# A change to a kernel

A Trainium2 kernel in raw Bass for eight cores. Each change is traced through the code before it is run; then its result is given, and at the end why.

## The inputs

From the reference program:

~~~python
D_MODEL = 1024
BATCH = 16
SEQ = 4096
DEPTH = 1
GRID_W = 64
CTX_LEN = 256
POOL_WIDTH = 512
POOL_WINDOWS = (2, 4, 8, 16)
POOL_GROUPS = len(POOL_WINDOWS)
POOL_GC = POOL_WIDTH // POOL_GROUPS
N_HEADS = 16
N_KV_HEADS = 4
GROUP = N_HEADS // N_KV_HEADS
HEAD_DIM = 64
ATTN_WIDTH = N_HEADS * HEAD_DIM
KV_WIDTH = N_KV_HEADS * HEAD_DIM
WINDOW = 128
Q_BLOCK = 128
ROPE_BASE = 10000.0
ROPE_AXIS_DIM = HEAD_DIM // 2
EPS = 1e-6
NEG_INF = -1e30
SPLITS = (POOL_WIDTH, POOL_WIDTH, ATTN_WIDTH, KV_WIDTH, KV_WIDTH, ATTN_WIDTH, 2 * D_MODEL)
IN_WIDTH = POOL_WIDTH * 2 + ATTN_WIDTH * 2 + KV_WIDTH * 2 + 2 * D_MODEL
K_OFF = 2 * POOL_WIDTH + ATTN_WIDTH
V_OFF = K_OFF + KV_WIDTH
kernel_name = "hybrid_pool_window_gqa_dit_block"
def setup_inputs(seed: int = 0) -> dict:
    key = jax.random.key(seed)
    ks = jax.random.split(key, 16)
    f32 = jnp.float32
    nrm = lambda k, shp, s: jax.random.normal(k, shp, f32) * s
    return {
        "x": nrm(ks[0], (BATCH, SEQ, D_MODEL), 1.0),
        "c": nrm(ks[1], (BATCH, D_MODEL), 1.0),
        "ctx": nrm(ks[2], (BATCH, CTX_LEN, D_MODEL), 1.0),
        "c_ctx": nrm(ks[3], (D_MODEL,), 1.0),
        "w_mod": nrm(ks[4], (DEPTH, D_MODEL, 3 * D_MODEL), 0.5 * D_MODEL ** -0.5),
        "b_mod": nrm(ks[5], (DEPTH, 3 * D_MODEL), 0.02),
        "norm_pre_g": 1.0 + nrm(ks[6], (DEPTH, D_MODEL), 0.05),
        "norm_post_g": 1.0 + nrm(ks[7], (DEPTH, D_MODEL), 0.05),
        "w_in": nrm(ks[8], (DEPTH, D_MODEL, IN_WIDTH), D_MODEL ** -0.5),
        "pool_w": nrm(ks[9], (DEPTH, POOL_GROUPS, POOL_GC, POOL_GC), POOL_GC ** -0.5),
        "pool_scale": 0.5 + nrm(ks[10], (DEPTH, POOL_WIDTH), 0.1),
        "sink": nrm(ks[11], (DEPTH, N_HEADS), 0.5),
        "w_branch_a": nrm(ks[12], (DEPTH, POOL_WIDTH, D_MODEL), POOL_WIDTH ** -0.5),
        "w_branch_b": nrm(ks[13], (DEPTH, ATTN_WIDTH, D_MODEL), ATTN_WIDTH ** -0.5),
        "w_out": nrm(ks[14], (DEPTH, D_MODEL, D_MODEL), D_MODEL ** -0.5),
    }
~~~

## The kernel

This version passes the check below. Parts that the changes do not touch are left out, as marked.

~~~python
import numpy as np
from contextlib import ExitStack
import concourse.bass as bass
import concourse.mybir as mybir
from concourse.ap import AP
from concourse.bass_utils import run_bass_kernel_spmd
F32 = mybir.dt.float32
BF16 = mybir.dt.bfloat16
AF = mybir.ActivationFunctionType
ALU = mybir.AluOpType
D = 1024
NCORES = 8
BPC = 2
CTX = 256
EPS = 1e-6
BIG = 3.0e38
NWB = 11
POOL_WINDOWS = (2, 4, 8, 16)
ENGINES = ("pe", "act", "dve", "pool", "sp")
class Buf:
    __slots__ = ("name", "last_w", "readers", "excl", "touch")
    def __init__(self, name, excl=False):
        self.name = name
        self.last_w = None
        self.readers = []
        self.touch = 0
        self.excl = excl
class Tracker:
    def __init__(self):
        self.ops = {e: [] for e in ENGINES}
        self.count = {}
        self.known = {e: {} for e in ENGINES}
        self.snap = {}
        self.opn = 0
    def _need(self, eng, ev, waits):
# ... lines 36 to 42 left out
        if val > self.count.get(key, 0):
            raise RuntimeError(f"pending event {ev} needed by {eng}")
        waits[key] = max(waits.get(key, 0), val)
    def _apply_waits(self, eng, waits):
        kn = self.known[eng]
        for key, val in waits.items():
# ... lines 49 to 51 left out
            if sn:
                for k2, v2 in sn.items():
                    if kn.get(k2, 0) < v2:
                        kn[k2] = v2
    def emit(self, eng, fn, reads=(), writes=(), inc=True, dma_sem=None):
        waits = {}
        self.opn += 1
# ... lines 59 to 87 left out
        for b in writes:
            b.last_w = ev
            b.readers = []
        self.ops[eng].append((sorted(waits.items()), fn, incspec))
        return ev
    def barrier(self):
        allv = dict(self.count)
        for eng in ENGINES:
# ... lines 96 to 102 left out
            if waits:
                self.ops[eng].append((sorted(waits.items()), None, None))
    def final_wait(self, eng, keys):
        waits = {k: self.count[k] for k in keys if self.count.get(k, 0) > 0}
        self._apply_waits(eng, waits)
        self.ops[eng].append((sorted(waits.items()), None, None))
    def replay_engine(self, eng, eobj, sems):
        for waits, fn, incspec in self.ops[eng]:
            for key, val in waits:
                eobj.wait_ge(sems[key], val)
            if fn is None:
                continue
            ins = fn(eobj)
            if incspec is not None:
                ins.then_inc(sems[incspec[0]], incspec[1])
def rope_tables(L):
    nt = L // 128
    t = np.arange(L)
    freqs = (10000.0 ** (-np.arange(16, dtype=np.float64) / 16.0)).astype(np.float32)
    out = np.zeros((128, 2, L), np.float64)
    for a, pos in enumerate((t // 64, t % 64)):
        ang = (freqs[:, None] * pos.astype(np.float32)[None, :]).astype(np.float32).astype(np.float64)
        for g in range(4):
            out[32 * g + 16 * a:32 * g + 16 * a + 16, 0] = np.cos(ang)
            out[32 * g + 16 * a:32 * g + 16 * a + 16, 1] = np.sin(ang)
    return np.ascontiguousarray(out.reshape(128, 2, nt, 128).transpose(2, 0, 1, 3).reshape(nt, 128, 256).astype(np.float32))
def edge_tables():
    out = np.ones((2, 4, 8), np.float64)
    for g, w in enumerate(POOL_WINDOWS):
        h = w // 2
        for c in range(8):
            if c < h:
                out[0, g, c] = w / (c + h)
            back = 8 - c
            if back < h:
                out[1, g, c] = w / (back + h)
    return np.ascontiguousarray(np.broadcast_to(out.reshape(1, 64), (128, 64)).astype(np.float32))
def mask_tables():
    kk = np.arange(128)[:, None]
    qq = np.arange(128)[None, :]
    m = np.zeros((128, 2, 128), np.float32)
    m[:, 0, :] = np.where(qq <= kk, BIG, 0.0)
    m[:, 1, :] = np.where(kk <= qq, BIG, 0.0)
    return m.reshape(128, 256)
def build_program(L, STOP=0):
    NT = L // 128
    nc = bass.Bass("TRN2", target_bir_lowering=False, dynamic_dma_scratch_size=2048)
    def din(name, shape):
        return nc.dram_tensor(name, list(shape), F32, kind="ExternalInput").ap()
    x_d = din("x", [BPC, L, D])
    ctx_d = din("ctx", [BPC, CTX, D])
    cT_d = din("cT", [128, 32])
    win_d = din("w_in", [NWB, 128, 4096])
    wa_d = din("w_a", [128, 4096])
    wb_d = din("w_b", [128, 8192])
    wout_d = din("w_o", [128, 8192])
    poolw_d = din("pool_w", [128, 512])
    wmod_d = din("w_mod", [6, 128, 4096])
    bmodT_d = din("b_modT", [128, 24])
# ... lines 162 to 165 left out
    sink_d = din("sink", [1, 16])
    rope_d = din("rope", [NT, 128, 256])
    wxa_d = din("w_xaT", [128, 4096])
    edge_d = din("edge", [128, 64])
    mask_d = din("mask", [128, 256])
    y_d = nc.dram_tensor("y", [BPC, L, D], F32, kind="ExternalOutput").ap()
    ggs_d = nc.dram_tensor("gg_scr", [BPC, D], F32, kind="ExternalOutput").ap()
    tr = Tracker()
    E = tr.emit
    es = ExitStack()
    semkeys = list(ENGINES)
    def pstep(t):
        return t[:].ap[0][0]
    def view(t, off, dims):
        a = t[:]
        return AP(a.tensor, a.offset + off, [[a.ap[0][0], 128]] + [list(d) for d in dims])
    def pview(t, p0, pn, off, dims):
        a = t[p0:p0 + pn]
        return AP(a.tensor, a.offset + off, [[a.ap[0][0], pn]] + [list(d) for d in dims])
    with es:
        def view2(t):
            a = t[:].bitcast(BF16)
            return AP(a.tensor, a.offset, [list(a.ap[0]), [1024, 8], [1, 1024]])
        def sb(name, shape, dt, stack=es):
            return stack.enter_context(nc.sbuf_tensor("s_" + name, list(shape), dt))
        W = sb("W", [128, NWB, 8, 512], BF16)
        Wa = sb("Wa", [128, 4, D], BF16)
        wmf = [sb(f"wmf{i}", [128, 8, 512], F32) for i in range(2)]
        Wb, Wo = [view2(t) for t in wmf]
        ident = sb("ident", [128, 128], BF16)
        ident4 = sb("ident4", [4, 4], F32)
        edge = sb("edge", [128, 2, 4, 8], F32)
        maskb = sb("maskb", [128, 2, 128], BF16)
        mh = sb("mh", [128, 1], F32)
        gs = sb("gs", [128, 32], F32)
        sh = sb("sh", [128, 32], F32)
        gg = sb("gg", [128, D], F32)
        esink = sb("esink", [128, 16], F32)
        NR = 4
        NH = 4
        NS = 4
        kTc = [sb(f"kTc{i}", [128, 2, CTX], BF16) for i in range(2)]
        vc = [sb(f"vc{i}", [128, 2, 4, 66], BF16) for i in range(2)]
        xs_ = [sb(f"xt{i}", [128, D], F32) for i in range(2)]
        xr = sb("xr", [128, D], F32)
        ropet = sb("ropet", [128, 2, 128], F32)
        xsb = sb("xsb", [128, D], BF16)
        hT = [sb(f"hT{i}", [128, 8, 128], BF16) for i in range(NH)]
        qT = [sb(f"qT{i}", [128, 2, 4, 128], BF16) for i in range(2)]
        scr = [sb(f"scr{i}", [128, 512], F32) for i in range(NS)]
        ub = sb("ub", [128, 512], F32)
        kT = [sb(f"kT{i}", [128, 2, 128], BF16) for i in range(NR)]
        Vr = [sb(f"Vr{i}", [128, 4, 66], BF16) for i in range(NR)]
        XW = NR * 128 + 16
        xp = sb("xp", [128, 4, XW], BF16)
        sA = sb("sA", [128, 4, 142], F32)
        sB = sb("sB", [128, 3, 140], F32)
        ttmp = sb("ttmp", [128, 512], BF16)
        Gb = sb("Gb", [128, D], BF16)
        Ga = sb("Ga", [128, 512], BF16)
        Tm = [sb(f"Tm{i}", [128, 512], BF16) for i in range(2)]
        PT = sb("PT", [128, 5, 4, 512], BF16)
        ya = sb("ya", [128, 512], BF16)
        yb = sb("yb", [128, D], BF16)
        hTc = AP(yb[:].tensor, yb[:].offset, [list(yb[:].ap[0]), [128, 8], [1, 128]])
        ybT = sb("ybT", [128, 8, 128], BF16)
        mg = sb("mg", [128, D], BF16)
        mgT = sb("mgT", [128, 8, 128], BF16)
        small = sb("small", [128, 48], F32)
        NPB = 8
        pbank = [es.enter_context(nc.psum_tensor(f"pb{i}", [128, 512], F32)) for i in range(NPB)]
        pbuf = [Buf(f"pb{i}", excl=True) for i in range(NPB)]
        def _lru(bufs):
            i = min(range(len(bufs)), key=lambda j: bufs[j].touch)
            tr.opn += 1
            bufs[i].touch = tr.opn
            return i
        def next_bank():
            i = _lru(pbuf)
            return pbank[i], pbuf[i]
        B = {}
        def bf(name):
            if name not in B:
                B[name] = Buf(name)
            return B[name]
        dma_sems = []
        def dsem(name):
            if name not in dma_sems:
                dma_sems.append(name)
            return name
        E("pool", lambda e: e.memset(mh[:], -0.5), writes=[bf("mh")])
        def ld(dst_ap, src_ap, bname):
            s_ = dsem("d_" + bname)
            E("sp", lambda e: e.dma_start(out=dst_ap, in_=src_ap), writes=[bf(bname)], dma_sem=s_)
        tmp_off = [0]
        def early(n):
            a = tmp_off[0]
            tmp_off[0] += n
            return xr[:, a:a + n]
# ... lines 265 to 270 left out
        EARLY = [bf(n) for n in ("sinkb", "cT", "sc", "mT", "bmodT", "gpreT", "grow0")]
        def make_ident(t, n, nm):
            E("pool", lambda e: e.memset(t[:], 0.0), writes=[bf(nm)])
            E("pool", lambda e: e.affine_select(out=t[:], in_=t[:], pattern=[[-1, n]], compare_op=ALU.not_equal,
                                                fill=1.0, base=0, channel_multiplier=1),
              reads=[bf(nm)], writes=[bf(nm)])
        make_ident(ident4, 4, "ident4")
        make_ident(ident, 128, "ident")
        def f32_blocks(t, off):
            a = t[:].bitcast(F32)
            return AP(a.tensor, a.offset + off, [list(a.ap[0]), [1, 4096]])
        def f32_at(t, off, k, n):
            a = t[:].bitcast(F32)
            return AP(a.tensor, a.offset + off + k * 512, [list(a.ap[0]), [1, n]])
        wm_home = {0: (wmf[0], None), 1: (wmf[1], None), 2: (W, 7), 3: (W, 9), 4: (wmf[0], None), 5: (wmf[1], None)}
        def wm_bufs(blk):
            return [bf(f"wmf{blk % 2}")] if wm_home[blk][1] is None else [bf(f"W{wm_home[blk][1] + i}") for i in range(2)]
        def wm_rhs(blk, k):
            t, b0 = wm_home[blk]
            return t[:, k, :] if b0 is None else f32_at(t, b0 * 2048, k, 512)
        def load_wmod(blk, q):
            t, b0 = wm_home[blk]
            dst = view(t, 0, [[1, 4096]]) if b0 is None else f32_blocks(t, b0 * 2048)
            E(q, lambda e: e.dma_start(out=dst, in_=wmod_d[blk]), writes=wm_bufs(blk), dma_sem=dsem(f"d_wm{blk}"))
        def load_cast(dst, src, bname, reads=(), also=()):
            E("pool", lambda e: e.dma_start(out=dst, in_=src), reads=reads, writes=[bf(bname)] + list(also), dma_sem=dsem("d_c" + bname))
        def load_w(blk, reads=()):
            load_cast(view(W, blk * 4096, [[1, 4096]]), win_d[blk], f"W{blk}", reads=reads)
        def flat2(t):
            a = t[:].bitcast(BF16)
            return AP(a.tensor, a.offset, [list(a.ap[0]), [1, 8192]])
        def mod_mm(blk):
            pg, pgb = next_bank()
            for k in range(8):
                E("pe", lambda e, k=k: e.matmul(out=pg[0:4, :], lhsT=sc[:, k * 4:(k + 1) * 4], rhs=wm_rhs(blk, k),
                                                start=(k == 0), stop=(k == 7)),
                  reads=wm_bufs(blk) + [bf("sc")], writes=[pgb], inc=(k == 7))
            return pg, pgb
        def mod_row(blk, pg, pgb):
            mr, mrb = scr[blk % 2][0:4, :], bf(f"scr{blk % 2}")
            E("dve", lambda e: e.tensor_copy(out=mr, in_=pg[0:4, :]), reads=[pgb], writes=[mrb])
# ... lines 312 to 339 left out
        def mod_end():
            E("dve", lambda e: e.tensor_copy(out=sh[:], in_=mT[:, 0:32]), reads=[bf("mT")], writes=[bf("sh")])
            E("dve", lambda e: e.scalar_tensor_tensor(out=view(gs, 0, [[4, 8], [1, 4]]), in0=view(mT, 32, [[4, 8], [1, 4]]), scalar=1.0,
                                                      in1=view(gpreT, 0, [[1, 8], [0, 4]]), op0=ALU.add, op1=ALU.mult),
              reads=[bf("mT"), bf("gpreT")], writes=[bf("gs")])
            E("dve", lambda e: e.tensor_scalar_mul(out=gs[:], in0=gs[:], scalar1=32.0), reads=[bf("gs")], writes=[bf("gs")])
        def weights_a():
            load_w(0, reads=[bf("W7")])
            load_cast(view(PT, 0, [[1, 4096]]), wxa_d, "wxaT")
            load_w(2)
            load_w(3)
        def weights_b():
            load_wmod(4, "pool")
            load_wmod(5, "pool")
            load_w(4)
            load_w(5)
            load_w(6)
            load_cast(view(maskb, 0, [[1, 256]]), mask_d, "maskb")
        def weights_c():
            load_w(7)
            load_cast(view(Wa, 0, [[1, 4096]]), wa_d, "Wa", also=[bf("st2"), bf("st3")])
            load_w(8)
        def weights_d():
            load_cast(flat2(wmf[0]), wb_d, "wmf0")
            load_w(9)
            load_w(10)
            load_cast(flat2(wmf[1]), wout_d, "wmf1")
        def load_gg(b):
            E("sp", lambda e: e.dma_start(out=gg[:], in_=ggs_d[b:b + 1, :].partition_broadcast(128)),
              reads=[bf("ggs0"), bf("ggs1")], writes=[bf("gg")], dma_sem=dsem("d_gg"))
        TT = BPC * NT
# ... lines 371 to 373 left out
        def next_scr():
            j = scr_n[0] % NS
            scr_n[0] += 1
            return scr[j], bf(f"scr{j}")
        def make_wp():
            for g in range(4):
                E("dve", lambda e, g=g: e.scalar_tensor_tensor(out=mg[:, g * 128:(g + 1) * 128], in0=scr[3][:, g * 128:(g + 1) * 128],
                                                               scalar=-1.0 / POOL_WINDOWS[g], in1=scr[2][:, g * 128:(g + 1) * 128],
                                                               op0=ALU.mult, op1=ALU.mult),
                  reads=[bf("scr2"), bf("scr3")], writes=[bf("Wp")])
        def fold_pool():
            for k in range(8):
                pb, pbb = next_bank()
                for g in range(4):
                    E("pe", lambda e, k=k, g=g, pb=pb: e.matmul(out=pb[:, g * 128:(g + 1) * 128], lhsT=view(PT, g * 1024 + k * 128, [[1, 128]]),
                                                                rhs=mg[:, g * 128:(g + 1) * 128], start=True, stop=True),
                      reads=[bf("wxaT"), bf("Wp")], writes=[pbb], inc=(g == 3))
                if k % 2 == 0:
                    E("act", lambda e, k=k, pb=pb: e.activation(out=W[:, 1, k, :], in_=pb[:, :], func=AF.Copy), reads=[pbb], writes=[bf("W1")])
                else:
                    E("dve", lambda e, k=k, pb=pb: e.tensor_copy(out=W[:, 1, k, :], in_=pb[:, :]), reads=[pbb], writes=[bf("W1b")])
        for j in range(NR):
            E("pool", lambda e, j=j: e.memset(Vr[j][:, :, 64:66], 1.0), writes=[bf(f"Vr{j}")])
        for j in range(BPC):
            E("pool", lambda e, j=j: e.memset(vc[j % 2][:, :, :, 64:66], 1.0), writes=[bf(f"vc{j % 2}_0"), bf(f"vc{j % 2}_1")])
        loads_n = [0]
        norms_n = [0]
        def load_item(kind, j):
            slot = loads_n[0] % 2
            loads_n[0] += 1
            src = ctx_d[j // 2, (j % 2) * 128:(j % 2 + 1) * 128, :] if kind == "ctx" else x_d[j // NT, (j % NT) * 128:(j % NT + 1) * 128, :]
            E("sp", lambda e: e.dma_start(out=xs_[slot][:], in_=src), writes=[bf(f"xt{slot}")], dma_sem=dsem(f"d_x{slot}"))
        def load_rope(t):
            E("sp", lambda e: e.dma_start(out=view(ropet, 0, [[1, 256]]), in_=rope_d[t % NT]), writes=[bf("ropet")], dma_sem=dsem("d_rope"))
        def norm_src():
            slot = norms_n[0] % 2
            return xs_[slot][:], bf(f"xt{slot}")
        def norm_sq(src=None):
            xt, xb = src or norm_src()
            E("act", lambda e: e.activation(out=xsb[:], in_=xt, func=AF.Square, accum_out=small[:, 0:1]),
              reads=[xb], writes=[bf("xsb"), bf("ss")])
        def norm_rs():
            E("dve", lambda e: e.tensor_scalar_add(out=small[:, 1:2], in0=small[:, 0:1], scalar1=c_eps1), reads=[bf("ss")], writes=[bf("ssb")])
            E("pool", lambda e: e.tensor_tensor(out=small[:, 2:3], in0=small[:, 1:2], in1=mh[:], op=ALU.pow),
              reads=[bf("ssb"), bf("mh")], writes=[bf("rstd")])
        def norm_sc(src=None):
            xt, xb = src or norm_src()
            if src is None:
                norms_n[0] += 1
            E("act", lambda e: e.activation(out=xsb[:], in_=xt, func=AF.Copy, scale=small[:, 2:3]),
              reads=[xb, bf("rstd")], writes=[bf("xsb")])
        def norm_front(src=None):
            norm_sq(src)
            norm_rs()
            norm_sc(src)
        STAGE = [(PT, 2048, "st0"), (PT, 3072, "st1"), (Wa, 0, "st2"), (Wa, 1024, "st3")]
        def staged(i):
            t, off, nm = STAGE[i]
            a = t[:].bitcast(F32)
            return AP(a.tensor, a.offset + off, [list(a.ap[0]), [1, D]]), bf(nm)
        def load_staged(i, src, reads=()):
            dst, b_ = staged(i)
            E("sp", lambda e: e.dma_start(out=dst, in_=src), reads=reads, writes=[b_], dma_sem=dsem(f"d_st{i}"))
        def yb_bufs(k):
            return [bf(f"yb{k // 2}_{2 * (k % 2) + r}") for r in range(2)]
        FRONT = 3
        ALL_YB = [b for k in range(8) for b in yb_bufs(k)]
        def turn(dst, src, rd, wr, sem):
            E("sp", lambda e: e.dma_start(out=dst, in_=src, transpose=True), reads=rd, writes=wr, dma_sem=dsem(sem))
        def turn_pe(src, rds, ks=range(8)):
            pb, pbb = next_bank()
            tp = pb[:].bitcast(BF16)
            for k in ks:
                E("pe", lambda e, k=k: e.transpose(out=tp[:, k * 128:(k + 1) * 128], in_=src[:, k * 128:(k + 1) * 128], identity=ident[:]),
                  reads=rds[k] + [bf("ident")], writes=[pbb], inc=(k == ks[-1]))
            return tp, pbb
        def norm_mod(dst, nm, j, src=None, srcb=None, also=False, ks=range(8)):
            for k in ks:
                E("dve", lambda e, k=k: e.tensor_scalar(out=dst[:, k, :], in0=(dst[:, k, :] if src is None else src[:, k * 128:(k + 1) * 128]),
                                                        scalar1=gs[:, k * 4 + j:k * 4 + j + 1], scalar2=sh[:, k * 4 + j:k * 4 + j + 1],
                                                        op0=ALU.mult, op1=ALU.add),
                  reads=[bf(f"{nm}_{k}") if src is None else srcb, bf("gs"), bf("sh")], writes=[bf(f"{nm}_{k}")] + (also(k) if also else []))
        def turn_lat(t):
            if t > FRONT:
                turn(hT[t % NH][:], xsb[:], [bf("xsb")], [bf(f"hT{t % NH}_{k}") for k in range(8)], f"d_thT{t % NH}")
# ... lines 459 to 466 left out
        CT = [(hTc, "hTc"), (ybT[:], "ybTc")]
        def ct_also(j, k=None):
            if j:
                return [bf("ybT")]
            return ALL_YB if k is None else yb_bufs(k)
        def turn_front(dst, names, also=()):
            tp, tpb = turn_pe(xsb, [[bf("xsb")]] * 8)
            flat = AP(dst.tensor, dst.offset, [list(dst.ap[0]), [1, D]])
            E("act", lambda e: e.activation(out=flat, in_=tp, func=AF.Copy), reads=[tpb], writes=[bf(n) for n in names] + list(also))
        def turn_ctx(j):
            h, hn = CT[j]
            turn_front(h, [f"{hn}_{k}" for k in range(8)], ct_also(j))
        def mod_ctx(j):
            h, hn = CT[j]
            norm_mod(h, hn, 2, also=lambda k: ct_also(j, k))
        def tok_cols(pb, pbb, h, hn, wblk, c0, n, last=True, also=()):
            for k in range(8):
                E("pe", lambda e, k=k: e.matmul(out=pb[:, c0:c0 + n], lhsT=h[:, k, :], rhs=W[:, wblk, k, c0:c0 + n],
                                                start=(k == 0), stop=(k == 7)),
                  reads=[bf(f"{hn}_{k}"), bf(f"W{wblk}")] + list(also), writes=[pbb], inc=(k == 7 and last))
        def feat_cols(pb, pbb, h, hn, wblk, nch=4, last=True, also=()):
            for c in range(nch):
                for k in range(8):
                    E("pe", lambda e, c=c, k=k: e.matmul(out=pb[:, c * 128:(c + 1) * 128], lhsT=W[:, wblk, k, c * 128:(c + 1) * 128], rhs=h[:, k, :],
                                                         start=(k == 0), stop=(k == 7)),
                      reads=[bf(f"{hn}_{k}"), bf(f"W{wblk}")] + list(also), writes=[pbb], inc=(k == 7 and c == nch - 1 and last))
        def tok_block(t, wblk):
            pb, pbb = next_bank()
            tok_cols(pb, pbb, hT[t % NH], f"hT{t % NH}", wblk, 0, 512)
            return pb, pbb
        def feat_block(t, wblk, also=()):
            pb, pbb = next_bank()
            feat_cols(pb, pbb, hT[t % NH], f"hT{t % NH}", wblk, also=also)
            return pb, pbb
        def kv_mm(h, hn, also=()):
            pb, pbb = next_bank()
            feat_cols(pb, pbb, h, hn, 0, nch=2, last=False)
            tok_cols(pb, pbb, h, hn, 0, 256, 256, also=also)
            return pb, pbb
        def P_kv(t):
            pb, pbb = kv_mm(hT[t % NH], f"hT{t % NH}")
            r = t % NR
            rp, rpb = ropet, bf("ropet")
            E("act", lambda e: e.activation(out=Vr[r][:, :, 0:64], in_=view(pb, 256, [[64, 4], [1, 64]]), func=AF.Copy),
              reads=[pbb], writes=[bf(f"Vr{r}")])
            s, sb_ = next_scr()
            E("dve", lambda e: e.tensor_tensor(out=view(s, 0, [[128, 2], [1, 128]]), in0=view(pb, 0, [[128, 2], [1, 128]]),
                                               in1=view(rp, 0, [[0, 2], [1, 128]]), op=ALU.mult), reads=[pbb, rpb], writes=[sb_])
            E("dve", lambda e: e.tensor_tensor(out=view(s, 256, [[128, 2], [1, 128]]), in0=view(pb, 128, [[-128, 2], [1, 128]]),
                                               in1=view(rp, 128, [[0, 2], [1, 128]]), op=ALU.mult), reads=[pbb, rpb], writes=[sb_])
            for x in range(2):
                E("pool", lambda e, x=x: e.tensor_tensor(out=kT[r][:, x, :], in0=s[:, x * 128:(x + 1) * 128], in1=s[:, 256 + x * 128:384 + x * 128],
                                                         op=(ALU.subtract if x == 0 else ALU.add)), reads=[sb_], writes=[bf(f"kT{r}")])
        def ctx_kv(b, j):
            h, hn = CT[j]
            pb, pbb = kv_mm(h, hn, also=ct_also(j))
            E("act", lambda e: e.activation(out=vc[b % 2][:, j, :, 0:64], in_=view(pb, 256, [[64, 4], [1, 64]]), func=AF.Copy),
              reads=[pbb], writes=[bf(f"vc{b % 2}_{j}")])
            E("act", lambda e: e.activation(out=kTc[b % 2][:, :, j * 128:(j + 1) * 128], in_=view(pb, 0, [[128, 2], [1, 128]]), func=AF.Copy),
              reads=[pbb], writes=[bf(f"kTc{b % 2}_{j}")])
        def xpv(off, g0, ng, n):
            return view(xp, g0 * XW + off, [[XW, ng], [1, n]])
        def P_xa(t):
            pb, pbb = feat_block(t, 1, also=[bf("W1b")])
            r = t % NR
            E("act", lambda e: e.activation(out=xpv(8 + r * 128, 0, 4, 128), in_=view(pb, 0, [[128, 4], [1, 128]]), func=AF.Copy),
              reads=[pbb], writes=[bf(f"xp{r}")])
            if r == NR - 1 and (t + 1) % NT:
                E("pool", lambda e: e.tensor_copy(out=xpv(0, 0, 4, 8), in_=xpv(NR * 128, 0, 4, 8)), reads=[bf(f"xp{r}")], writes=[bf("xpl")])
            if r == 0:
                if t % NT:
                    E("pool", lambda e: e.tensor_copy(out=xpv(8 + NR * 128, 0, 4, 8), in_=xpv(8, 0, 4, 8)), reads=[bf("xp0")], writes=[bf("xpr")])
                else:
                    E("pool", lambda e: e.memset(xpv(0, 0, 4, 8), 0.0), writes=[bf("xpl")])
        def P_q(t):
            q = qT[t % 2]
            rp, rpb = ropet, bf("ropet")
            def mul(pbx, pbxb, cs):
                s, sb_ = next_scr()
                E("dve", lambda e: e.tensor_tensor(out=view(s, 0, [[128, 4], [1, 128]]), in0=view(pbx, 0, [[128, 4], [1, 128]]),
                                                   in1=view(rp, cs * 128, [[0, 4], [1, 128]]), op=ALU.mult), reads=[pbxb, rpb], writes=[sb_])
                return s, sb_
            def comb(x, a, b_, op):
                E("pool", lambda e: e.tensor_tensor(out=view(q, x * 512, [[1, 512]]), in0=a[0][:], in1=b_[0][:], op=op),
                  reads=[a[1], b_[1]], writes=[bf(f"qT{t % 2}_{x}")])
# ... lines 552 to 560 left out
            yield
        def gb(t, nb):
            pb, pbb = tok_block(t, 4 + nb)
            E("act", lambda e: e.activation(out=ttmp[:], in_=pb[:, :], func=AF.Tanh, scale=0.5), reads=[pbb], writes=[bf("ttmp")])
            E("dve", lambda e: e.scalar_tensor_tensor(out=Gb[:, nb * 512:(nb + 1) * 512], in0=ttmp[:], scalar=1.0, in1=pb[:, :],
                                                      op0=ALU.add, op1=ALU.mult),
              reads=[bf("ttmp"), pbb], writes=[bf(f"Gb{nb}")])
        def ga(t):
            pb, pbb = feat_block(t, 6)
            E("act", lambda e: e.activation(out=ttmp[:], in_=pb[:, :], func=AF.Tanh, scale=0.5), reads=[pbb], writes=[bf("ttmp")])
            E("dve", lambda e: e.scalar_tensor_tensor(out=Ga[:], in0=ttmp[:], scalar=1.0, in1=pb[:, :], op0=ALU.add, op1=ALU.mult),
              reads=[bf("ttmp"), pbb], writes=[bf("Ga")])
        def pool1(t):
# ... lines 574 to 579 left out
            def av(g0, ng, off, n):
                return view(sA, g0 * 142 + off, [[142, ng], [1, n]])
            def bv(g0, ng, off, n):
                return view(sB, (g0 - 1) * 140 + off, [[140, ng], [1, n]])
            def add(out, x, y, reads, writes):
                E("pool", lambda e: e.tensor_tensor(out=out, in0=x, in1=y, op=ALU.add), reads=reads, writes=writes)
            add(av(0, 4, 0, 142), xpv(o - 8, 0, 4, 142), xpv(o - 7, 0, 4, 142), rd, [a])
            add(bv(1, 3, 0, 140), av(1, 3, 0, 140), av(1, 3, 2, 140), [a], [b_])
            add(av(2, 2, 0, 136), bv(2, 2, 0, 136), bv(2, 2, 4, 136), [b_], [a])
            add(bv(3, 1, 0, 128), av(3, 1, 0, 128), av(3, 1, 8, 128), [a], [b_])
            res = [(av(0, 1, 7, 128), a), (bv(1, 1, 6, 128), b_), (av(2, 1, 4, 128), a), (bv(3, 1, 0, 128), b_)]
            if i == 0 or i == NT - 1:
                sd = 0 if i == 0 else 1
                c0 = 0 if i == 0 else 120
                offs = [av(0, 1, 7 + c0, 8), bv(1, 1, 6 + c0, 8), av(2, 1, 4 + c0, 8), bv(3, 1, c0, 8)]
                for g in range(4):
                    E("pool", lambda e, g=g, v=offs[g]: e.tensor_tensor(out=v, in0=v, in1=view(edge, (sd * 4 + g) * 8, [[8, 1], [1, 8]]), op=ALU.mult),
                      reads=[res[g][1], bf("edge")], writes=[res[g][1]])
            return res
        def pool2(t, res):
            r = t % NR
            for g in range(4):
                E("dve", lambda e, g=g: e.scalar_tensor_tensor(out=view(ya, g * 128, [[128, 1], [1, 128]]), in0=xpv(8 + r * 128, g, 1, 128),
                                                               scalar=float(POOL_WINDOWS[g]), in1=res[g][0], op0=ALU.mult, op1=ALU.subtract),
                  reads=[bf(f"xp{r}"), res[g][1]], writes=[bf(f"ya{g}")] + ([bf("ya")] if g == 0 else []))
            E("dve", lambda e: e.tensor_tensor(out=ya[:], in0=ya[:], in1=Ga[:], op=ALU.mult),
              reads=[bf(f"ya{g}") for g in range(4)] + [bf("Ga")], writes=[bf("ya")] + [bf(f"ya{g}") for g in range(4)])
        def blocks_of(t):
            i = t % NT
            out = []
            if i > 0:
                out.append(("lat", (t - 1) % NR, 0))
            out.append(("lat", t % NR, None))
            if i < NT - 1:
                out.append(("lat", (t + 1) % NR, 1))
            out += [("ctx", 0, None), ("ctx", 1, None)]
            return out
        def visit(t, jb):
            kind, idx, mk = blocks_of(t)[jb]
            b = (t // NT) % 2
            q = qT[t % 2]
            banks = [next_bank() for g in range(4)]
            for x in range(2):
                for g in range(4):
                    if kind == "lat":
                        lk, kb = pview(kT[idx], 32 * g, 32, x * 128, [[1, 128]]), bf(f"kT{idx}")
                    else:
                        lk, kb = pview(kTc[b], 32 * g, 32, x * CTX + idx * 128, [[1, 128]]), bf(f"kTc{b}_{idx}")
                    rq = pview(q, 32 * g, 32, x * 512, [[1, 512]])
                    E("pe", lambda e, lk=lk, rq=rq, g=g, x=x: e.matmul(out=banks[g][0][:, :], lhsT=lk, rhs=rq, start=(x == 0), stop=(x == 1)),
                      reads=[kb, bf(f"qT{t % 2}_{x}")], writes=[banks[g][1]], inc=(x == 1))
            for g in range(4):
                E("act", lambda e, g=g: e.activation(out=PT[:, jb, g, :], in_=banks[g][0][:, :], func=AF.Exp, scale=0.125),
                  reads=[banks[g][1]], writes=[bf(f"PT{jb}_{g}")] + ([bf(f"st{jb - 2}")] if t == 0 and jb in (2, 3) else []))
        def mask(t, jb):
            mk = blocks_of(t)[jb][2]
            if mk is None:
                return
            for hh in range(2):
                v = view(PT, (jb * 4 + 2 * hh) * 512, [[128, 8], [1, 128]])
                bs = [bf(f"PT{jb}_{2 * hh}"), bf(f"PT{jb}_{2 * hh + 1}")]
                E("dve", lambda e, v=v: e.tensor_tensor(out=v, in0=v, in1=view(maskb, mk * 128, [[0, 8], [1, 128]]), op=ALU.min),
                  reads=bs + [bf("maskb")], writes=bs)
        def pv(t, g):
            bl = blocks_of(t)
            b = (t // NT) % 2
            ob, obb = next_bank()
            for r in range(4):
                for jb, (kind, idx, mk) in enumerate(bl):
                    if kind == "lat":
                        rv, vb_ = pview(Vr[idx], 0, 128, g * 66, [[1, 65]]), bf(f"Vr{idx}")
                    else:
                        rv, vb_ = pview(vc[b], 0, 128, (idx * 4 + g) * 66, [[1, 65]]), bf(f"vc{b}_{idx}")
                    E("pe", lambda e, r=r, jb=jb, rv=rv: e.matmul(out=ob[:, r * 128:r * 128 + 65], lhsT=PT[:, jb, g, r * 128:(r + 1) * 128], rhs=rv,
                                                                 start=(jb == 0), stop=(jb == len(bl) - 1)),
                      reads=[bf(f"PT{jb}_{g}"), vb_], writes=[obb], inc=(r == 3 and jb == len(bl) - 1))
            dn, rc = 8 + 4 * g, 24 + 4 * g
            E("dve", lambda e: e.tensor_tensor(out=small[:, dn:dn + 4], in0=view(ob, 64, [[128, 4]]), in1=esink[:, 4 * g:4 * g + 4], op=ALU.add),
              reads=[obb, bf("esink")], writes=[bf(f"den{g}")])
            E("dve", lambda e: e.reciprocal(out=small[:, rc:rc + 4], in_=small[:, dn:dn + 4]), reads=[bf(f"den{g}")], writes=[bf(f"rec{g}")])
            for r in range(4):
                co = (4 * g + r) * 64
                E("dve", lambda e, r=r, co=co: e.scalar_tensor_tensor(out=yb[:, co:co + 64], in0=ob[:, r * 128:r * 128 + 64],
                                                                     scalar=small[:, rc + r:rc + r + 1], in1=Gb[:, co:co + 64],
                                                                     op0=ALU.mult, op1=ALU.mult),
                  reads=[obb, bf(f"rec{g}"), bf(f"Gb{g // 2}")], writes=[bf(f"yb{g}_{r}")])
        def do_ybT(t):
            if t >= FRONT:
                turn(ybT[:], yb[:], ALL_YB, [bf("ybT")], "d_tyb")
            else:
                tp, tpb = turn_pe(yb, [yb_bufs(c) for c in range(8)])
                E("dve", lambda e: e.tensor_copy(out=view(ybT, 0, [[1, 1024]]), in_=tp), reads=[tpb], writes=[bf("ybT")])
        tm_n = [0]
        def gm(t, wblk):
            j = tm_n[0] % 2
            tm_n[0] += 1
            pb, pbb = tok_block(t, wblk)
            E("act", lambda e: e.activation(out=Tm[j][:], in_=pb[:, :], func=AF.Tanh, scale=0.5), reads=[pbb], writes=[bf(f"Tm{j}")])
            return Tm[j], bf(f"Tm{j}")
        def gate_mul(tm, pb, pbb, s, sb_):
            E("dve", lambda e: e.scalar_tensor_tensor(out=s[:], in0=tm[0][:], scalar=1.0, in1=pb[:, :], op0=ALU.add, op1=ALU.mult),
              reads=[tm[1], pbb], writes=[sb_])
            return s, sb_
        def A_mm(tm, rd):
            pa, pab = next_bank()
            for k in range(4):
# ... lines 686 to 688 left out
            return gate_mul(tm, pa, pab, ub, bf("ub"))
        def B_mm(tm, rd, u):
            pbk, pbkb = next_bank()
            for k in range(8):
# ... lines 693 to 698 left out
        def do_mgT(t):
            if t >= FRONT - 1:
                turn(mgT[:], mg[:], [bf("mg0"), bf("mg1")], [bf("mgT")], "d_tmg")
            else:
                tp, tpb = turn_pe(mg, [[bf(f"mg{c // 4}")] for c in range(8)])
                E("act", lambda e: e.activation(out=view(mgT, 0, [[1, 1024]]), in_=tp, func=AF.Copy), reads=[tpb], writes=[bf("mgT")])
        def turn_mg_half(h):
            tp, tpb = turn_pe(mg, [[bf(f"mg{c // 4}")] for c in range(8)], ks=range(4 * h, 4 * h + 4))
            E("act", lambda e: e.activation(out=view(hT[TT % NH], h * 512, [[1, 512]]), in_=tp[:, h * 512:(h + 1) * 512], func=AF.Copy),
              reads=[tpb], writes=[bf(f"hT{TT % NH}_{k}") for k in range(4 * h, 4 * h + 4)])
# ... lines 709 to 738 left out
        def load_res(t):
            E("sp", lambda e: e.dma_start(out=xr[:], in_=x_d[t // NT, (t % NT) * 128:(t % NT + 1) * 128, :]), writes=[bf("xr0"), bf("xr1")] + (EARLY if t == 0 else []),
              dma_sem=dsem("d_xr"))
        def out_mm(t, nb, src=mgT, nm=None):
            pb, pbb = next_bank()
            for k in range(8):
# ... lines 745 to 753 left out
        def out_stat(t):
            E("dve", lambda e: e.scalar_tensor_tensor(out=small[:, 5:6], in0=small[:, 3:4], scalar=c_eps2, in1=small[:, 4:5], op0=ALU.add, op1=ALU.add),
              reads=[bf("ss2_0"), bf("ss2_1")], writes=[bf("ss2s")])
            E("pool", lambda e: e.tensor_tensor(out=small[:, 6:7], in0=small[:, 5:6], in1=mh[:], op=ALU.pow),
              reads=[bf("ss2s"), bf("mh")], writes=[bf("r2")])
        def out_evac(t, so):
            for nb in range(2):
                s, sb_ = so[nb]
                E("dve", lambda e, nb=nb, s=s: e.scalar_tensor_tensor(out=xr[:, nb * 512:(nb + 1) * 512], in0=s[:], scalar=small[:, 6:7],
                                                                    in1=xr[:, nb * 512:(nb + 1) * 512], op0=ALU.mult, op1=ALU.add),
                  reads=[sb_, bf("r2"), bf(f"xr{nb}")], writes=[bf(f"xr{nb}")])
            E("sp", lambda e: e.dma_start(out=y_d[t // NT, (t % NT) * 128:(t % NT + 1) * 128, :], in_=xr[:]), reads=[bf("xr0"), bf("xr1")], writes=[bf("xr0"), bf("xr1")],
              dma_sem=dsem("d_y"))
        seq = [("ctx", 0), ("ctx", 1)] + [("lat", t) for t in range(2, TT)]
        seq_n = [0]
        def next_load():
            if seq_n[0] < len(seq):
                load_item(*seq[seq_n[0]])
                seq_n[0] += 1
        def start_loads():
            next_load()
            next_load()
        def period(p):
            hasA, hasG, hasP, hasO = 0 <= p < TT, 0 <= p - 1 < TT, 0 <= p + 1 < TT, 0 <= p - 2 < TT
            nxt = p >= 0 and p + 2 < TT
            nb = len(blocks_of(p)) if hasA else 0
            visits = iter(range(nb))
            pend = []
            def vis():
                for m in pend:
                    mask(p, m)
                pend.clear()
                jb = next(visits, None)
                if jb is not None:
                    visit(p, jb)
                    pend.append(jb)
            if p == 1:
                load_gg(0)
            if hasO:
                load_res(p - 2)
            vis()
            if hasP:
                P_kv(p + 1)
            if hasG:
                tm = gm(p - 1, 7)
            vis()
            if hasG:
                u = A_mm(tm, 0)
            if hasO:
                so = [out_mm(p - 2, nb_) for nb_ in range(2)]
                out_stat(p - 2)
                if (p - 1) % NT == 0 and p - 1 < TT:
                    load_gg((p - 1) // NT)
            vis()
            if hasP:
                P_xa(p + 1)
            if hasG:
                tm = gm(p - 1, 8)
            vis()
            if hasO:
                out_evac(p - 2, so)
            if nxt:
                norm_sq()
            q = P_q(p + 1) if hasP else iter(())
            next(q, None)
            if nxt:
                norm_rs()
            next(q, None)
# ... lines 822 to 937 left out
        for k in list(ENGINES) + dma_sems:
            sems[k] = es.enter_context(nc.semaphore(k))
        with nc.Block() as block:
            @block.sync
            def _(e):
                tr.replay_engine("sp", e, sems)
            @block.scalar
            def _(e):
                tr.replay_engine("act", e, sems)
            @block.vector
            def _(e):
                tr.replay_engine("dve", e, sems)
            @block.gpsimd
            def _(e):
                tr.replay_engine("pool", e, sems)
            @block.tensor
            def _(e):
                tr.replay_engine("pe", e, sems)
# ... lines 956 to 959 left out
    def split_halves(a, nr):
        a = a.reshape(D, 4, nr, 2, 2, 16)
        return a.transpose(0, 4, 2, 1, 3, 5).reshape(D, -1)
# ... lines 963 to 972 left out
    def blocks(a):
        n = a.shape[1] // 512
        return f(a.reshape(8, 128, n, 512).transpose(2, 1, 0, 3).reshape(n, 128, 4096))
    def rows(a):
        return f(a.reshape(-1, 128, a.shape[1]).transpose(1, 0, 2).reshape(128, -1))
# ... lines 978 to 997 left out
_PROGRAMS = {}
def kernel_impl(x, c, ctx, c_ctx, w_mod, b_mod, norm_pre_g, norm_post_g, w_in, pool_w, pool_scale,
                sink, w_branch_a, w_branch_b, w_out):
    x = np.asarray(x, dtype=np.float32)
    c = np.asarray(c, dtype=np.float32)
    ctx = np.asarray(ctx, dtype=np.float32)
    c_ctx = np.asarray(c_ctx, dtype=np.float32)
    Bn, L, _ = x.shape
# ... lines 1006 to 1010 left out
        bs = slice(core * BPC, (core + 1) * BPC)
# ... lines 1012 to 1026 left out
def kernel(**inputs):
    return kernel_impl(**inputs)
~~~

## The check

Each version is built for the chip and then run in the instruction-level simulator with its race detector on. The run must end, and the outputs must be finite and agree with the reference within bounds. A version can fail by a data race, a semaphore race, a deadlock, NaN or inf, wrong values, a read of memory that it has not written, or a refusal by the build. The simulator fills memory that was never written with NaN and refuses most reads of bytes that still belong to an earlier tile.

## Change 1, to the kernel above

~~~diff
--- before.py
+++ after.py
@@ -138,12 +138,14 @@
                 out[1, g, c] = w / (back + h)
     return np.ascontiguousarray(np.broadcast_to(out.reshape(1, 64), (128, 64)).astype(np.float32))
 def mask_tables():
-    kk = np.arange(128)[:, None]
-    qq = np.arange(128)[None, :]
-    m = np.zeros((128, 2, 128), np.float32)
-    m[:, 0, :] = np.where(qq <= kk, BIG, 0.0)
-    m[:, 1, :] = np.where(kk <= qq, BIG, 0.0)
-    return m.reshape(128, 256)
+    p = np.arange(128)[:, None]
+    q = np.arange(128)[None, :]
+    lo = p < 64
+    m = np.zeros((128, 256), np.float32)
+    m[:, 0:128] = np.where(np.where(lo, p <= q, q <= p), BIG, 0.0)
+    m[:, 128:192] = np.where(lo & (q[:, 0:64] <= p), BIG, 0.0)
+    m[:, 192:256] = np.where(~lo & (p <= q[:, 64:128]), BIG, 0.0)
+    return m
 def build_program(L, STOP=0):
     NT = L // 128
     nc = bass.Bass("TRN2", target_bir_lowering=False, dynamic_dma_scratch_size=2048)
@@ -202,6 +204,7 @@
         gg = sb("gg", [128, D], F32)
         esink = sb("esink", [128, 16], F32)
         NR = 4
+        NV = 3
         NH = 4
         NS = 4
         kTc = [sb(f"kTc{i}", [128, 2, CTX], BF16) for i in range(2)]
@@ -214,8 +217,9 @@
         qT = [sb(f"qT{i}", [128, 2, 4, 128], BF16) for i in range(2)]
         scr = [sb(f"scr{i}", [128, 512], F32) for i in range(NS)]
         ub = sb("ub", [128, 512], F32)
-        kT = [sb(f"kT{i}", [128, 2, 128], BF16) for i in range(NR)]
-        Vr = [sb(f"Vr{i}", [128, 4, 66], BF16) for i in range(NR)]
+        kT = sb("kT", [128, NR, 2, 128], BF16)
+        Vr = [sb(f"Vr{i}", [128, 4, 66], BF16) for i in range(NV)]
+        VA = sb("VA", [128, 4, 66], BF16)
         XW = NR * 128 + 16
         xp = sb("xp", [128, 4, XW], BF16)
         sA = sb("sA", [128, 4, 142], F32)
@@ -392,8 +396,10 @@
                     E("act", lambda e, k=k, pb=pb: e.activation(out=W[:, 1, k, :], in_=pb[:, :], func=AF.Copy), reads=[pbb], writes=[bf("W1")])
                 else:
                     E("dve", lambda e, k=k, pb=pb: e.tensor_copy(out=W[:, 1, k, :], in_=pb[:, :]), reads=[pbb], writes=[bf("W1b")])
-        for j in range(NR):
-            E("pool", lambda e, j=j: e.memset(Vr[j][:, :, 64:66], 1.0), writes=[bf(f"Vr{j}")])
+        def v_ones(j):
+            E("pool", lambda e: e.memset(Vr[j][:, :, 64:66], 1.0), writes=[bf(f"Vr{j}")])
+        for j in range(NV):
+            v_ones(j)
         for j in range(BPC):
             E("pool", lambda e, j=j: e.memset(vc[j % 2][:, :, :, 64:66], 1.0), writes=[bf(f"vc{j % 2}_0"), bf(f"vc{j % 2}_1")])
         loads_n = [0]
@@ -503,19 +509,41 @@
             feat_cols(pb, pbb, h, hn, 0, nch=2, last=False)
             tok_cols(pb, pbb, h, hn, 0, 256, 256, also=also)
             return pb, pbb
+        zeroed = set()
+        def V_edges(t):
+            i, o = t % NT, (t - 1) % NV
+            prev, nxt = Vr[o], Vr[(t + 1) % NV]
+            pb_, nb_ = bf(f"Vr{o}"), bf(f"Vr{(t + 1) % NV}")
+            def half(dst, h, src, rd, wr):
+                d = pview(dst, 64 * h, 64, 0, [[1, 264]])
+                if src is None:
+                    E("pool", lambda e: e.memset(d, 0.0), writes=[wr])
+                else:
+                    sp_ = pview(src, 64 * h, 64, 0, [[1, 264]])
+                    E("pool", lambda e: e.tensor_copy(out=d, in_=sp_), reads=[rd], writes=[wr])
+            half(VA, 1, prev if i > 0 else None, pb_, bf("VA"))
+            half(VA, 0, nxt if i < NT - 1 else None, nb_, bf("VA"))
+            half(prev, 1, nxt if i < NT - 1 else None, nb_, pb_)
+            if i == 0:
+                half(prev, 0, None, None, pb_)
+            if i in (0, NT - 1):
+                zeroed.add(o)
         def P_kv(t):
             pb, pbb = kv_mm(hT[t % NH], f"hT{t % NH}")
             r = t % NR
             rp, rpb = ropet, bf("ropet")
-            E("act", lambda e: e.activation(out=Vr[r][:, :, 0:64], in_=view(pb, 256, [[64, 4], [1, 64]]), func=AF.Copy),
-              reads=[pbb], writes=[bf(f"Vr{r}")])
+            if t % NV in zeroed:
+                zeroed.discard(t % NV)
+                v_ones(t % NV)
+            E("act", lambda e: e.activation(out=Vr[t % NV][:, :, 0:64], in_=view(pb, 256, [[64, 4], [1, 64]]), func=AF.Copy),
+              reads=[pbb], writes=[bf(f"Vr{t % NV}")])
             s, sb_ = next_scr()
             E("dve", lambda e: e.tensor_tensor(out=view(s, 0, [[128, 2], [1, 128]]), in0=view(pb, 0, [[128, 2], [1, 128]]),
                                                in1=view(rp, 0, [[0, 2], [1, 128]]), op=ALU.mult), reads=[pbb, rpb], writes=[sb_])
             E("dve", lambda e: e.tensor_tensor(out=view(s, 256, [[128, 2], [1, 128]]), in0=view(pb, 128, [[-128, 2], [1, 128]]),
                                                in1=view(rp, 128, [[0, 2], [1, 128]]), op=ALU.mult), reads=[pbb, rpb], writes=[sb_])
             for x in range(2):
-                E("pool", lambda e, x=x: e.tensor_tensor(out=kT[r][:, x, :], in0=s[:, x * 128:(x + 1) * 128], in1=s[:, 256 + x * 128:384 + x * 128],
+                E("pool", lambda e, x=x: e.tensor_tensor(out=kT[:, r, x, :], in0=s[:, x * 128:(x + 1) * 128], in1=s[:, 256 + x * 128:384 + x * 128],
                                                          op=(ALU.subtract if x == 0 else ALU.add)), reads=[sb_], writes=[bf(f"kT{r}")])
         def ctx_kv(b, j):
             h, hn = CT[j]
@@ -604,50 +632,65 @@
                   reads=[bf(f"xp{r}"), res[g][1]], writes=[bf(f"ya{g}")] + ([bf("ya")] if g == 0 else []))
             E("dve", lambda e: e.tensor_tensor(out=ya[:], in0=ya[:], in1=Ga[:], op=ALU.mult),
               reads=[bf(f"ya{g}") for g in range(4)] + [bf("Ga")], writes=[bf("ya")] + [bf(f"ya{g}") for g in range(4)])
-        def blocks_of(t):
-            i = t % NT
-            out = []
-            if i > 0:
-                out.append(("lat", (t - 1) % NR, 0))
-            out.append(("lat", t % NR, None))
-            if i < NT - 1:
-                out.append(("lat", (t + 1) % NR, 1))
-            out += [("ctx", 0, None), ("ctx", 1, None)]
-            return out
+        BLOCKS = (("own", 0), ("ctx", 0), ("near", 0), ("far", 0), ("ctx", 1))
         def visit(t, jb):
-            kind, idx, mk = blocks_of(t)[jb]
-            b = (t // NT) % 2
+            kind, idx = BLOCKS[jb]
+            i, b = t % NT, (t // NT) % 2
+            own = t % NR
+            prev = (t - 1) % NR if i > 0 else own
+            nxt = (t + 1) % NR if i < NT - 1 else own
             q = qT[t % 2]
             banks = [next_bank() for g in range(4)]
+            def score(g, x, out, lk, rq, kb):
+                E("pe", lambda e: e.matmul(out=out, lhsT=lk, rhs=rq, start=(x == 0), stop=(x == 1)),
+                  reads=kb + [bf(f"qT{t % 2}_{x}")], writes=[banks[g][1]], inc=(x == 1))
             for x in range(2):
                 for g in range(4):
-                    if kind == "lat":
-                        lk, kb = pview(kT[idx], 32 * g, 32, x * 128, [[1, 128]]), bf(f"kT{idx}")
+                    pbk = banks[g][0]
+                    if kind == "far":
+                        for h, sl in ((0, prev), (1, nxt)):
+                            score(g, x, pbk[64 * h:64 * h + 64, 0:256], pview(kT, 32 * g, 32, sl * 256 + x * 128 + 64 * h, [[1, 64]]),
+                                  pview(q, 32 * g, 32, x * 512 + 64 * h, [[128, 4], [1, 64]]), [bf(f"kT{sl}")])
+                        continue
+                    if kind == "own":
+                        lk, kb = pview(kT, 32 * g, 32, own * 256 + x * 128, [[1, 128]]), [bf(f"kT{own}")]
+                    elif kind == "near":
+                        lk = pview(kT, 32 * g, 32, nxt * 256 + x * 128, [[(prev - nxt) * 256 + 64, 2], [1, 64]])
+                        kb = [bf(f"kT{prev}"), bf(f"kT{nxt}")]
                     else:
-                        lk, kb = pview(kTc[b], 32 * g, 32, x * CTX + idx * 128, [[1, 128]]), bf(f"kTc{b}_{idx}")
-                    rq = pview(q, 32 * g, 32, x * 512, [[1, 512]])
-                    E("pe", lambda e, lk=lk, rq=rq, g=g, x=x: e.matmul(out=banks[g][0][:, :], lhsT=lk, rhs=rq, start=(x == 0), stop=(x == 1)),
-                      reads=[kb, bf(f"qT{t % 2}_{x}")], writes=[banks[g][1]], inc=(x == 1))
+                        lk, kb = pview(kTc[b], 32 * g, 32, x * CTX + idx * 128, [[1, 128]]), [bf(f"kTc{b}_{idx}")]
+                    score(g, x, pbk[:, :], lk, pview(q, 32 * g, 32, x * 512, [[1, 512]]), kb)
+            if kind == "far":
+                for g in range(4):
+                    E("act", lambda e, g=g: e.activation(out=view(PT, (jb * 4 + g) * 512, [[128, 4], [1, 64]]), in_=view(banks[g][0], 0, [[64, 4], [1, 64]]),
+                                                         func=AF.Exp, scale=0.125),
+                      reads=[banks[g][1]], writes=[bf(f"PT{jb}_{g}")] + ([bf(f"st{jb - 2}")] if t == 0 else []))
+                return
             for g in range(4):
                 E("act", lambda e, g=g: e.activation(out=PT[:, jb, g, :], in_=banks[g][0][:, :], func=AF.Exp, scale=0.125),
                   reads=[banks[g][1]], writes=[bf(f"PT{jb}_{g}")] + ([bf(f"st{jb - 2}")] if t == 0 and jb in (2, 3) else []))
         def mask(t, jb):
-            mk = blocks_of(t)[jb][2]
-            if mk is None:
-                return
+            kind = BLOCKS[jb][0]
+            parts = {"near": [(0, 0, 0, 128)], "far": [(64, 0, 192, 64), (0, 0, 128, 64)]}.get(kind, [])
             for hh in range(2):
-                v = view(PT, (jb * 4 + 2 * hh) * 512, [[128, 8], [1, 128]])
+                o = (jb * 4 + 2 * hh) * 512
                 bs = [bf(f"PT{jb}_{2 * hh}"), bf(f"PT{jb}_{2 * hh + 1}")]
-                E("dve", lambda e, v=v: e.tensor_tensor(out=v, in0=v, in1=view(maskb, mk * 128, [[0, 8], [1, 128]]), op=ALU.min),
-                  reads=bs + [bf("maskb")], writes=bs)
+                for co, ci, cm, n in parts:
+                    E("dve", lambda e, co=co, ci=ci, cm=cm, n=n, o=o: e.tensor_tensor(
+                        out=view(PT, o + co, [[128, 8], [1, n]]), in0=view(PT, o + ci, [[128, 8], [1, n]]),
+                        in1=view(maskb, cm, [[0, 8], [1, n]]), op=ALU.min),
+                      reads=bs + [bf("maskb")], writes=bs)
         def pv(t, g):
-            bl = blocks_of(t)
+            bl = BLOCKS
             b = (t // NT) % 2
             ob, obb = next_bank()
             for r in range(4):
-                for jb, (kind, idx, mk) in enumerate(bl):
-                    if kind == "lat":
-                        rv, vb_ = pview(Vr[idx], 0, 128, g * 66, [[1, 65]]), bf(f"Vr{idx}")
+                for jb, (kind, idx) in enumerate(bl):
+                    if kind == "near":
+                        rv, vb_ = pview(VA, 0, 128, g * 66, [[1, 65]]), bf("VA")
+                    elif kind != "ctx":
+                        sl = (t if kind == "own" else t - 1) % NV
+                        rv, vb_ = pview(Vr[sl], 0, 128, g * 66, [[1, 65]]), bf(f"Vr{sl}")
                     else:
                         rv, vb_ = pview(vc[b], 0, 128, (idx * 4 + g) * 66, [[1, 65]]), bf(f"vc{b}_{idx}")
                     E("pe", lambda e, r=r, jb=jb, rv=rv: e.matmul(out=ob[:, r * 128:r * 128 + 65], lhsT=PT[:, jb, g, r * 128:(r + 1) * 128], rhs=rv,
@@ -776,7 +819,7 @@
         def period(p):
             hasA, hasG, hasP, hasO = 0 <= p < TT, 0 <= p - 1 < TT, 0 <= p + 1 < TT, 0 <= p - 2 < TT
             nxt = p >= 0 and p + 2 < TT
-            nb = len(blocks_of(p)) if hasA else 0
+            nb = len(BLOCKS) if hasA else 0
             visits = iter(range(nb))
             pend = []
             def vis():
@@ -794,6 +837,8 @@
             vis()
             if hasP:
                 P_kv(p + 1)
+            if hasA:
+                V_edges(p)
             if hasG:
                 tm = gm(p - 1, 7)
             vis()
~~~

### Trace

1. The hunks, in order.
   - `mask_tables`: same [128, 256] table, new contents.
   - `NV = 3`: the V ring goes from 4 slots to 3.
   - `kT`: one tensor [128, 4, 2, 128]. `VA` is new, [128, 4, 66].
   - `v_ones`: the ones memset, now callable again.
   - `V_edges` and `zeroed`: Pool copies and memsets on 64-partition halves of `VA` and `Vr[(t-1)%3]`.
   - `P_kv`: V goes to `Vr[t % NV]`, kT to `kT[:, r, x, :]`.
   - `BLOCKS`: five fixed visits, own, ctx0, near, far, ctx1. `visit`, `mask` and `pv` follow it.
   - `period`: `nb = len(BLOCKS)`, and `V_edges(p)` after `P_kv(p + 1)`.

2. Space. Old kT: 4 × 512 B. New kT: 2048 B. Old Vr: 4 × 528 B. New: 3 × 528 B plus VA 528 B. Growth is zero.

3. Near keys. `nxt * 256 + x * 128` with `[[(prev - nxt) * 256 + 64, 2], [1, 64]]` gives next keys 0..63, then prev keys 64..127.
   - t=0: prev=own=0, nxt=1, step -192, start 256 then 64.
   - t=1: prev 0, nxt 2, step -448, start 512 then 64.
   - t=4: prev 3, nxt 1, step 576, start 256 then 832 (3·256+64).
   - t=31: own 3, prev 2, step -192, start 768 then 576.
   
   The largest reach, with x=1, is 832+128+63 = 1023, the row's last element. Nothing leaves the tensor, and partitions come only from dim 0 at 32g. The negative step is small enough for a 16-bit field.

4. Near mask. Row p<64 is next key p, allowed if p <= q. Row p>=64 is prev key p, allowed if q <= p. The old tables said `kk <= qq` for next and `qq <= kk` for prev, so these agree.

5. Far scores. h=0 writes `pbk[0:64, 0:256]` from prev keys 0..63 and queries 0..63 of four heads. h=1 writes partitions 64..127 from next keys 64..127 and queries 64..127. Do the two starts in one bank clear each other? The Trainium skill's PSUM page puts the cleared bits at bank times written 32-partition quadrants. Here those are quadrants 0-1 and 2-3, so each x=1 pass adds to its own x=0 result. Each g has its own bank, so different row tiles do not share one. The output is 256 columns against a rhs of 4×64; the counts agree, and each operand is SBUF in and PSUM out.

6. Far probabilities. Exp writes PT columns r*128+0..63 on all partitions from bank columns r*64+0..63, all of them written. Columns 64..127 are then made by the first mask part `(64, 0, 192, 64)`: the mask at 192 is zero for p<64 and keeps p <= q for upper rows. The second part `(0, 0, 128, 64)` keeps lower rows with q <= p and zeroes the upper. Is the order of parts right? The copy out reads columns 0..63 before the in-place min changes them, on one in-order DVE, with both instructions naming the PT bufs as read and written. Columns 64..127 are never read before that write. The three sets (own 128 keys, near halves, far halves) cover the old three blocks exactly. Omitted far quarters are q>=64 against prev keys <64 and q<64 against next keys >=64, which the old masks zeroed.

7. Is the far mask emitted before pv? `pend` holds jb 3 until the fifth `vis()`, which masks and then visits jb 4. The old interior tile also had five visits, and pv reads PT4, so the fifth call precedes pv. jb 4 is ctx and needs no mask.

8. V for middle t=5: own slot 2, prev slot 1, next slot 0. `half(VA, 1, prev)` saves prev rows 64..127; `half(VA, 0, nxt)` puts next rows 0..63 beside them, which matches near. `half(prev, 1, nxt)` then gives slot 1 prev rows 0..63 and next rows 64..127, which matches far. Each copy carries all 264 columns, the ones included. Source and destination partitions coincide, so the Pool warning about reads across Q7 cores does not apply. The save precedes the overwrite on the same cores and buffer name.

9. Can slot 1 be damaged early? Tile 4's V is own in `pv(4)`. PT is single-buffered and `visit(5, 0)` at the head of period 5 rewrites PT0, so `pv(4)` is emitted before `V_edges(5)`, whose write on `Vr1` meets those readers. `P_kv(7)` in period 6 then refills slot 7%3=1, after `pv(5)`. `P_kv(6)` in period 5 fills slot 0, last used as far by `pv(4)`, also emitted earlier. Three slots suffice.

10. First trip. t=0: o=2, next slot 1, filled by `P_kv(1)` just before `V_edges(0)`. VA rows 64..127 are zero, rows 0..63 come from slot 1, slot 2 rows 64..127 from slot 1, rows 0..63 zero. The false prev rows use own keys, so their exponentials are finite, and the zero V rows, ones column included, remove them from both sums. `zeroed` = {2}; `P_kv(2)` in period 1 runs `v_ones(2)` first.

11. Batch border and end. t=31: o=0, next None; VA rows 0..63 and slot 0 rows 64..127 are zeroed. `P_kv(32)` wrote slot 2, untouched. t=32: o=1, zeros in VA rows 64..127 and slot 1 rows 0..63, with next slot 0. Slot 0 was refilled by `P_kv(33)` in period 32 after `v_ones(0)`. Slot 1 gets its ones back in `P_kv(34)`. t=63: next is None, so the missing `P_kv(64)` is not needed.

12. Events. V_edges reads slots written by ACT, which itself waited on Pool's ones, under the same names. VA's first read is in pv, after two Pool writes under `VA`. emit and _need are partly left out; the same read and write lists are passed.

13. Visit order against producers. near and far need kT of p+1; `P_kv(p + 1)` comes after the first `vis()`, and near is the third. ctx0 moves at t=0 from third visit to second. Is kTc0_0 written by then? The line calling `ctx_kv` is left out, so nothing printed shows it late; seq loads both ctx tiles ahead of lat 2, which period 0 norms. PT2 and PT3 at t=0 still name st0 and st1, and the DVE write to PT3 columns 64.. follows the Exp that waited. PT4 is newly written at t=0; the printed staging uses only jb 0..3.

14. Weighing. No fault was found in masks, slots, zeroing or ordering. The riskiest new access is the in-place overwrite of `Vr[(t-1)%3]`. It is closed by `half(VA, 1, prev ...)` being emitted first and by `P_kv` refilling that slot with `v_ones` where zeroed. Residual doubt lies in the hidden ctx emission and the builder's view of the multi-dimension matmul operands. The forecast is a pass.

Verdict before the run: it passes the check (chance of passing: 85 in 100).

### Result

The version was refused by the build.

~~~text
AssertionError: matmul: the stationary operand (lhsT) lowers to [[1024, 32], [-192, 2], [1, 64]], which must be a [K, M] pattern with exactly one free dimension (got 3 dims including the partition dim); slice or rearrange lhsT so its free dims merge (the compiler back end: "RHS AP can only have one free dimension")
  line 998, in build_program: @block.tensor
  line 1000, in _: tr.replay_engine("pe", e, sems)
  line 115, in replay_engine: ins = fn(eobj)
  line 645, in <lambda>: E("pe", lambda e: e.matmul(out=out, lhsT=lk, rhs=rq, start=(x == 0), stop=(x == 1)),
~~~

## Trying a fix

The build refuses a matmul whose lhsT is [[1024, 32], [-192, 2], [1, 64]]. 1024 is the row of the joined `kT` (4·2·128), 32 the partitions of one g. In the near branch `(prev - nxt) * 256 + 64` is -256 + 64 = -192 at t=0, where prev is 0 and nxt is 1. The pair [-192, 2] cannot merge with [1, 64], so the stationary operand keeps two free dimensions; only one is allowed. The added `lk = pview(kT, ... nxt * 256 ...)` line set it off. The repair can load the two 64-key runs separately while keeping next keys on rows 0..63 and prev keys on 64..127. Two matmuls per pass, as far has, do this without copying keys. All other printed lhsT patterns in `visit` have one free dimension.

~~~diff
--- before.py
+++ after.py
@@ -656,6 +656,8 @@
                         lk, kb = pview(kT, 32 * g, 32, own * 256 + x * 128, [[1, 128]]), [bf(f"kT{own}")]
                     elif kind == "near":
-                        lk = pview(kT, 32 * g, 32, nxt * 256 + x * 128, [[(prev - nxt) * 256 + 64, 2], [1, 64]])
-                        kb = [bf(f"kT{prev}"), bf(f"kT{nxt}")]
+                        for h, sl in ((0, nxt), (1, prev)):
+                            score(g, x, pbk[64 * h:64 * h + 64, :], pview(kT, 32 * g, 32, sl * 256 + x * 128 + 64 * h, [[1, 64]]),
+                                  pview(q, 32 * g, 32, x * 512, [[1, 512]]), [bf(f"kT{sl}")])
+                        continue
                     else:
                         lk, kb = pview(kTc[b], 32 * g, 32, x * CTX + idx * 128, [[1, 128]]), [bf(f"kTc{b}_{idx}")]
~~~

Each near lhsT now has the single free pair [1, 64]. The halves write partitions 0..63 and 64..127, hence separate quadrants, so neither start clears the other's bits. The Exp still waits for the bank's last counted matmul. No memory is added. The main risk was hidden behind this refusal: far pairs a flat 256-column output with a 4×64 rhs, which the build has not yet judged. The left-out emission of `ctx_kv` is a smaller doubt. Chance of passing: 82 in 100.

The patched version failed with a data race.

~~~text
RaceCondition: Serialization hazard (Pool instruction with Q7 core 4 writing SBUF partitions 64-79 then Pool instruction with Q7 core 0 writing SBUF partitions 64-79): the earlier instruction is Pool instruction #44 and engine Pool is only synchronized with Pool instructions through #43 when the current instruction issues; two Q7 cores both reading, or both writing, the same 16 SBUF partitions at the same time can corrupt data and hang the Pool engine (seen on trn2 hardware). Make the Pool engine wait for the earlier instruction's completion before it issues the current one.
Earlier instruction:
I-13263 :  PL TensorTensor out=[dt.bfloat16@s_kT_set+384:[[1024, 128], [1, 128]]] in=[dt.float32@s_scr3_set+128:[[512, 128], [1, 128]], dt.float32@s_scr3_set+384:[[512, 128], [1, 128]]] op=AluOpType.add  update:S[pool]++1
Current instruction:
[cut]
~~~

### A second try, on top of the first

The first try's cause was right: the refusal is gone, and a race it hid now shows. The earlier instruction, Pool #44, writes `s_kT_set+384` over 128 partitions: slot 1, x=1 (256 + 128), the second add of `P_kv(1)`, where core 4 serves partitions 64-79. Pool is synchronized only through #43. The current instruction is cut, but the next printed Pool emission is likely `half(VA, 1, None, ...)` of `V_edges(0)`, a memset starting at partition 64. Cores count from the operand's start, so its core 0 writes 64-79 too. Step 8's claim that equal source and destination partitions suffice is wrong. Every h=1 memset or copy starts at partition 64, against full-width Pool work before and after. DVE has no Q7 split, so moving `half` there covers both sides; `emit` still receives its reads and writes.

~~~diff
--- before.py
+++ after.py
@@ -518,8 +518,8 @@
                 d = pview(dst, 64 * h, 64, 0, [[1, 264]])
                 if src is None:
-                    E("pool", lambda e: e.memset(d, 0.0), writes=[wr])
+                    E("dve", lambda e: e.memset(d, 0.0), writes=[wr])
                 else:
                     sp_ = pview(src, 64 * h, 64, 0, [[1, 264]])
-                    E("pool", lambda e: e.tensor_copy(out=d, in_=sp_), reads=[rd], writes=[wr])
+                    E("dve", lambda e: e.tensor_copy(out=d, in_=sp_), reads=[rd], writes=[wr])
             half(VA, 1, prev if i > 0 else None, pb_, bf("VA"))
             half(VA, 0, nxt if i < NT - 1 else None, nb_, bf("VA"))
~~~

After the patch every printed Pool compute instruction starts at partition 0, so each core keeps its own 16 partitions. `v_ones` stays on Pool and meets the DVE writes under the same `Vr` names; `pv` waits for them under `VA` and `Vr`. Waits point only to events emitted earlier, so no cycle arises, and no space is added. What remains is the numerical run and races further on, chiefly where left-out lines emit `pv` and `ctx_kv`. Chance of passing: 84 in 100.

The patched version passed the check.

The patch cures both faults for the check; the patched version was not run on a chip. The run confirms the two-matmul near visit and `half` on DVE. It does not show that the h=0 halves had to move: they start at partition 0. The patch gives up the single near matmul per pass and the placement of the edge copies on Pool. That `V_edges(0)` held the current instruction remains the try's inference.

## Why change 1 failed

The build's message gives the first rule: a matmul's stationary operand may keep only one free dimension after merging. Two 64-key runs merge only if the step between them is 64, which needs `prev == nxt`. No near tile has that. Before the change each block read the keys of one tile as `[[1, 128]]`. The moving operand may keep `[[128, 4], [1, 64]]`, as the passing far visit shows, so the limit concerns `lhsT`.

The second rule is settled for trn2. In a Pool compute instruction the Q7 cores are counted from the operand's start partition, and two cores that both read or both write the same 16 partitions at once are a hazard. A full-width instruction and one starting at 64 therefore give partitions 64..127 to different cores. Pool needs a completion wait or an explicit drain between them, or the two must give each partition to the same core, or one of them has to leave Pool. Before the change the printed Pool compute instructions all started at partition 0, so each core kept its own partitions.

On a chip. The build refuses this version, so no program exists and nothing reaches a chip.

The trace in hindsight. Step 3 went wrong. It computed the outer steps (-192, -448, 576), then tested only bounds, dim 0 and field width: "The negative step is small enough for a 16-bit field." It took any in-range pattern to be fit as a stationary operand. The printed code gave the cue: every printed `lhsT` before the change has one free run, such as `[[1, 128]]` or `h[:, k, :]`, and this is the first with two that cannot merge.

Step 5 checked shapes for the far operands only, and those stand in the patched version. Step 14 named "multi-dimension matmul operands" as residual doubt without singling out `lhsT` or resolving it.

Step 8 compared source and destination within one copy, and the save with the overwrite, both starting at 64. It did not compare a half starting at 64 with the full-width adds of `P_kv` emitted just before. The first try's forecast missed that as well, and its run showed the race.

To carry over. When a change gathers a matmul's `lhsT` from two places in one access pattern, compute the outer step for each tile and check that it equals the inner run's length, so that the free dims merge into one. Bounds and field width do not settle this. When a change adds a Pool compute instruction or moves its start partition, compare that start with those of the Pool compute instructions before and after it, whatever tensors they use. Where the starts give shared partitions to different cores and both instructions read or both write them, look for a wait on the earlier one's completion.
